# A change to a kernel

A Trainium2 kernel in raw Bass. Each change is traced through the code before it is run; then its result is given, and at the end why.

## The inputs

From the reference program:

~~~python
D_MODEL = 1024
BATCH = 1
SEQ = 512
DEPTH = 2
DEC_BATCH = 8
DEC_SEQ = 8
PAST_LEN = 1024
PAGE_SIZE = 128
HEAD_DIM = 64
GLA_HEADS = D_MODEL // 256
GLA_DV = 64
GLA_DK = 32
GLA_RANK = 16
GLA_TAU = 16.0
HGRN_HEADS = D_MODEL // 256
HGRN_DK = 64
HGRN_DV = 64
ATT_HEADS = D_MODEL // 128
DILATED_GROUPS = ((128, 1), (512, 4), (2048, 16))
WINDOW_MAX = 2048
ROT_DIM = HEAD_DIM // 4
ROPE_THETA = 500000.0
CHUNK = 64
D_FF = 2816
N_EXPERTS = 8
TOP_K = 2
D_FF_EXPERT = 1408
EPS = 1e-6
MIX_WIDTH = GLA_HEADS * GLA_DV + HGRN_HEADS * HGRN_DV + ATT_HEADS * HEAD_DIM
IN_SPLITS = (
    GLA_HEADS * GLA_DK,
    GLA_HEADS * GLA_DK,
    GLA_HEADS * GLA_DV,
    GLA_RANK,
    GLA_HEADS * GLA_DV,
    HGRN_HEADS * HGRN_DK,
    HGRN_HEADS * HGRN_DK,
    HGRN_HEADS * HGRN_DV,
    HGRN_HEADS * HGRN_DV,
    ATT_HEADS * HEAD_DIM,
    ATT_HEADS * HEAD_DIM,
    ATT_HEADS * HEAD_DIM,
)
N_IN = sum(IN_SPLITS)
N_DENSE = (DEPTH + 1) // 2
N_MOE = DEPTH // 2
~~~

The reference program's inputs, by name, type and shape:

~~~text
x_prompt: float32 [1, 512, 1024]
x_sample: float32 [8, 8, 1024]
state_gla: float32 [2, 8, 4, 32, 64]
state_hgrn: float32 [2, 8, 4, 64, 64]
cache_k_win: float32 [2, 8, 1024, 8, 64]
cache_v_win: float32 [2, 8, 1024, 8, 64]
norm_mix_g: float32 [2, 1024]
w_in: float32 [2, 1024, 3344]
gla_w_gate_up: float32 [2, 16, 128]
gla_b_gate: float32 [2, 128]
gla_norm_g: float32 [2, 64]
hgrn_lb_logits: float32 [2, 256]
hgrn_norm_g: float32 [2, 64]
attn_q_norm_g: float32 [2, 64]
attn_k_norm_g: float32 [2, 64]
w_out: float32 [2, 1024, 1024]
norm_ffn_g: float32 [2, 1024]
ffn_w_gate: float32 [1, 1024, 2816]
ffn_w_up: float32 [1, 1024, 2816]
ffn_w_down: float32 [1, 2816, 1024]
moe_w_router: float32 [1, 1024, 8]
moe_w_gate: float32 [1, 8, 1024, 1408]
moe_w_up: float32 [1, 8, 1024, 1408]
moe_w_down: float32 [1, 8, 1408, 1024]
~~~

## The kernel

This version passes the check below. Parts that the changes do not touch are left out, as marked.

~~~python
from contextlib import ExitStack
import numpy as np
import concourse.bass as bass
from concourse import mybir
F32 = mybir.dt.float32
F32R = mybir.dt.float32r
U32 = mybir.dt.uint32
ALU = mybir.AluOpType
ACT = mybir.ActivationFunctionType
AX = mybir.AxisListType
P = 128
D_MODEL, SEQ, DEPTH, NB, DEC, PAST = 1024, 512, 2, 8, 8, 1024
NS = NB * DEC
T = SEQ + NS
HALF = T // 2
KC = D_MODEL // P
TT = SEQ // P
EPS = 1e-6
HEADS_A = HEADS_B = 4
DK_A, DK_B, DV, DH = 32, 64, 64, 64
# ... lines 21 to 23 left out
FE = 11
EXPERTS = (2, 8)
# ... lines 26 to 28 left out
R = 6
SLOT = FE * P
# ... lines 31 to 48 left out
NFEAT = sum(HAS_W)
NV = 8
U_IN = NV + NFEAT
U_OUT = KC
U_EXP = 2 * FE + KC
RING0 = [0, U_IN + U_OUT + EXPERTS[0] * U_EXP]
NVU = NV - 2
UD0 = [0, NVU + U_OUT + EXPERTS[0] * U_EXP]
UD_ITEMS = UD0[1] + NVU + U_OUT
# ... lines 58 to 64 left out
N_ROW = 1 + SUB
ITEM_AT = {x: n for n, x in enumerate(ITEMS)}
CAP = 160
N_EXP = 8
# ... lines 69 to 86 stand in the diff
          ("mask8", NS), ("ident", P), ("bones", P),
          ("rot", P), ("reset", T), ("maskb", NB), ("riota", 8), ("before", P), ("slots", MAX_ITEMS), ("tokens", TT + 1), ("heads4", 4), ("heads2", 2),
          ("to_row", P + BLK - 1), ("of_row16", P), ("of_row8", NS)]
COFF, _o = {}, 0
# ... lines 91 to 160 left out
    return np.ascontiguousarray(np.concatenate([c[n].astype(np.float32) for n, _ in CONSTS], 1))
def build(nc, d):
    ctx = ExitStack()
    with ctx:
        def sb(name, cols):
            return ctx.enter_context(nc.sbuf_tensor(name, [P, cols], F32))
        def sem(name):
            return ctx.enter_context(nc.semaphore(name))
        def tiles(ap, n):
            return ap.rearrange("p (n t) -> p n t", n=n)
        X = tiles(sb("residual", KC * T), KC)
        ring = tiles(sb("weight_ring", R * SLOT), R)
        C = sb("constants", NCONST)
        const = {n: C[:, o:o + w] for n, (o, w) in COFF.items()}
# ... lines 175 to 178 left out
        item_tab = ctx.enter_context(nc.sbuf_tensor("item_table", [1, MAX_ITEMS + 2], mybir.dt.int32))
        N_LIN, N_SCR = 13 * T, 12736
        N_PROJ = 7 * T
        with ExitStack() as over:
            over.enter_context(nc.sbuf_tensor("below_proj_1", [P, (TT + 1) * D_MODEL + N_LIN], F32))
            Ph = tiles(over.enter_context(nc.sbuf_tensor("proj_in_hi", [P, KC * T], F32R)), KC)
            over.enter_context(nc.sbuf_tensor("below_proj_2", [P, 8 * T + N_PROJ], F32))
            Pl = tiles(over.enter_context(nc.sbuf_tensor("proj_in_lo", [P, KC * T], F32R)), KC)
            Uh, Ul = (tiles(over.enter_context(nc.sbuf_tensor(n, [P, 2 * 1024], F32R)), 2) for n in ("proj_weights_hi", "proj_weights_lo"))
        with ExitStack() as over:
            Hh, Hl = (tiles(over.enter_context(nc.sbuf_tensor(n, [P, KC * T], F32R)), KC) for n in ("ffn_in_hi", "ffn_in_lo"))
# ... lines 190 to 195 stand in the diff
        G = tiles(LIN[:, 9 * T:13 * T], 4)
        H = tiles(sb("normed_or_mixed", KC * T), KC)
        mix = H
        qk_ = sb("attn_qk", 8 * T)
        QK = tiles(qk_, 8)
        SCR = sb("scratch", N_SCR)
# ... lines 202 to 204 left out
        def carve(base, *sizes):
            out, o = [], 0
            for s in sizes:
                out.append(base[:, o:o + s])
                o += s
            return out
# ... lines 211 to 241 left out
        S = H[:, 4:8, :].rearrange("p a t -> p (a t)")[:, 0:CT * 4 * DV].rearrange("p (c k v) -> p c k v", c=CT, k=4)
# ... lines 243 to 255 left out
        N_STEP = TT * (AH // 2)
        PTs = tiles(pt_, 2)
        Os = LIN[:, 7168:7168 + P]
        Qs = LIN[:, 6144:7168].rearrange("p (b h q) -> p b h q", b=NB, h=4)
# ... lines 260 to 278 stand in the diff
        xd = nc.dram_tensor("normed_rows", (T + CAP, D_MODEL), F32, kind="Internal").ap()
        tab = nc.dram_tensor("slot_table", ((MAX_ITEMS + 1) * CAP, 2), U32, kind="Internal").ap()
        ps = ctx.enter_context(nc.psum_tensor("ps", [P, 8, 512], F32))
        def pair(k):
# ... lines 283 to 285 left out
        router_in = sem("router_in")
        x_in, c_in, rest_in, w_land = [sem(f"x_in{i}") for i in range(4)], sem("vectors_in"), sem("consts_in"), [sem(f"weights_in{i}") for i in range(R)]
        s0_in = [sem("gla_state_in"), sem("hgrn_state_in")]
        piece_in = [sem(f"cache_piece_in{i}") for i in range(NPC)]
        stored_s, shifted = sem("states_out"), sem("caches_shifted")
        stored_kv = sem("new_kv_out")
        lb_exp, lb_ready, eps_ready, kt_zero = (sem(n) for n in ("lb_exp", "lb_ready", "eps_ready", "kt_zeroed"))
        sq_ready, sq_used, rinv_ready, h_ready = (sem(n) for n in ("sq_ready", "sq_used", "rinv_ready", "h_ready"))
        h_odd = sem("odd_h_lo_ready")
        v_ready, v_half = sem("v_ready"), sem("v_product")
        unit_done, pe_job, act_job, dve_job = (sem(n) for n in ("unit_done", "pe_job", "act_job", "dve_job"))
        out_evac = sem("out_evac")
        dch, ach = sem("dve_chain"), sem("act_chain")
        lf_abs, lf_ready = sem("lf_abs"), sem("logf_ready")
# ... lines 300 to 304 left out
        e_ready, at_done, ats_done = (sem(n) for n in (
            "in_block_rows", "in_block_spread", "in_block_spread_samples"))
        upd_done, s_ready, vbd_ready, vbd_used, supd_done, sn_ready = (sem(n) for n in (
            "upd_done", "s_ready", "vbd_ready", "vbd_used", "supd_done", "sn_ready"))
        o_done, osq_ready, oss_done, orinv_ready, mixl_ready = (sem(n) for n in (
            "o_done", "osq_ready", "oss_done", "orinv_ready", "mixl_ready"))
        sc_done, sc_free, mx_ready, p_ready, pn_ready, pt_ps, pt_ready, pv_done, mixc_ready = (sem(n) for n in (
            "sc_done", "sc_free", "mx_ready", "p_ready", "pn_ready", "pt_ps", "pt_ready", "pv_done", "mixc_ready"))
        qs_ready, spv_half, os_ready, os_turned = (sem(n) for n in ("qs_ready", "spv_half", "sample_out_ready", "sample_out_turned"))
        ssc_done, ssc_free, smx_ready, sp_ready, spt_ps, spt_ready, spv_done, smix_ready = (sem(n) for n in (
            "ssc_done", "ssc_free", "smx_ready", "sp_ready", "spt_ps", "spt_ready", "spv_done", "smix_ready"))
        sig_ready = sem("sig_ready")
        pf_ready, phi_ready, uhi_ready, u_split = (sem(n) for n in (
            "proj_float_ready", "proj_hi_ready", "proj_weights_hi_ready", "proj_weights_split"))
        hf_ready, hhi_ready, whi_ready, w_split, prod_ready, hidhi_ready, hidlo_ready = (sem(n) for n in (
            "h_float_ready", "h_hi_ready", "weights_hi_ready", "weights_split", "hidden_float", "hidden_hi", "hidden_lo"))
        xtok_ps, xtok_ready, htok_ps, htok_ready, rexp, rexp_done, chosen, ranked, coded, items_ready = (
            sem(n) for n in ("xtok_ps", "xtok_ready", "htok_ps", "htok_ready", "gate_diff", "gate_exp", "chosen", "ranked",
                             "coded", "items_ready"))
        lt_done, lt_ready, rl_done = sem("logits_by_expert"), sem("logits_by_expert_copied"), sem("logits_done")
        spare_in, xd_in, tab_in = sem("spare_rows_in"), sem("normed_rows_out"), sem("slot_table_filled")
# ... lines 326 to 334 stand in the diff
        def pf_ffn(L):
            return PF0[L] + U_OUT
        released = []
        for L in range(DEPTH):
            for half in range(2):
# ... lines 340 to 346 stand in the diff
            n = piece_order.index((b, part))
            return L * len(piece_order) + n, n % NPC
        last_piece, piece_count = {}, {}
        uses, user = [0] * NPC, [None] * NPC
        for L in range(DEPTH):
            for b, part in piece_order:
                m, slot = cache_piece(L, b, part)
# ... lines 354 to 357 left out
        def piece_landed(eng, L, b, part):
            m, slot = cache_piece(L, b, part)
            eng.wait_ge(piece_in[slot], 16 * piece_count[m])
            return pieces[slot]
        Y_FIRST = 16 * (TT + 1 + 1)
# ... lines 363 to 366 left out
        def _(sp):
# ... lines 368 to 386 left out
            for L in range(DEPTH):
# ... lines 388 to 405 left out
                for u in range(U_OUT):
# ... lines 407 to 410 left out
                    if u == R - 1:
# ... lines 412 to 417 left out
                        for at, (b, part) in enumerate(piece_order):
# ... lines 419 to 422 left out
                            m, slot = cache_piece(L, b, part)
                            if at >= NPC:
                                _, bb, pp = last_piece[m]
                                sp.wait_ge((ssc_done, ssc_done, spv_half, spv_done)[pp], L * NB + bb + 1)
                            if part < 2:
                                sp.dma_start(tiles(pieces[slot], 2), d["kcache"][L, b][:, 2 * part:2 * part + 2]).then_inc(piece_in[slot], 16)
                            else:
                                k = 4 * (part - 2)
                                sp.dma_start(tiles(pieces[slot], 4), d["vcache"][L, b][:, k:k + 4]).then_inc(piece_in[slot], 16)
# ... lines 432 to 434 left out
                with sp.Fori(0, EXPERTS[L]) as e:
                    for j in range(U_EXP):
                        s = (base_ring + j) % R
                        sp.wait_ge(unit_done, e * U_EXP + (base_ud + j - R + 1))
                        if j < 2 * FE:
                            src = d["w_gu"][bass.ds(e * (2 * FE) + j, 1)].rearrange("o p c -> (o p) c")
                            sp.dma_start(ring[:, s, 0:1024], src).then_inc(w_land[s], 16)
                            if j % 2 == 0 and j < 20:
                                shift(e * 5 + (3 + j // 4), (j // 2) % 2)
                        else:
                            src = d["w_dn"][bass.ds(e * KC + (j - 2 * FE), 1)].rearrange("o p c -> (o p) c")
# ... lines 446 to 451 stand in the diff
                sp.dma_start(d["y"][tt * P:tt * P + rows], X_tok[0:rows, tt, :]).then_inc(y_first, 16)
            for tt in range(TT + 1):
# ... lines 454 to 473 stand in the diff
        def _(pool):
            pool.wait_ge(rest_in, 16)
            for L in range(DEPTH):
                for c in range(KC):
                    pool.wait_ge(phi_ready, L * KC + c + 1)
                    nc.gpsimd.tensor_tensor(Pl[:, c, :], sq[:, c % 4, :], Ph[:, c, :], ALU.subtract).then_inc(h_ready, 1)
                for u in range(2):
                    pool.wait_ge(*released[RING0[L] + U_IN + u - R])
# ... lines 482 to 572 left out
            def load_slots(rows):
                for st, w in PART:
                    pool.dma_start(got[st][0:w], rows(st * P, w)).then_inc(rows_in, 16)
            def fetch():
                for st, w in PART:
                    nc.gpsimd.indirect_dma_start(XT[st][0:w], None, xd, by_rows(got[st][0:w, 0:1])).then_inc(x_land, 16)
            def add_rows(done):
                for st, w in PART:
                    nc.gpsimd.indirect_dma_start(d["y"], by_rows(put[st][0:w, 0:1]), YT[st][0:w], None,
                                                 compute_op=ALU.add).then_inc(done, 16)
# ... lines 583 to 590 left out
            load_slots(lambda o, w: tab[o:o + w])
            pool.wait_ge(rows_in, 32)
            pool.wait_ge(xd_in, 16 * (TT + 1))
            fetch()
# ... lines 595 to 623 stand in the diff
        @block.scalar
        def _(act):
            chain = [0]
            def link(op):
# ... lines 628 to 630 left out
            def norm(k, buf, out, wait_x, between=lambda c: None):
                for c in range(KC):
# ... lines 633 to 636 left out
                    nc.scalar.activation(buf[:, c % 4, :], X[:, c, :], ACT.Square).then_inc(sq_ready, 1)
                act.wait_ge(sq_used, KC * k + KC)
                link(nc.scalar.activation(split(out), pair(0), ACT.Ln, bias=eps_col, scale=1.0 / D_MODEL))
                nc.scalar.activation(out, out, ACT.Exp, scale=-0.5).then_inc(rinv_ready, 1)
# ... lines 641 to 644 left out
            for L in range(DEPTH):
# ... lines 646 to 663 left out
                for n in range(10):
# ... lines 665 to 668 left out
                    half, tt = n // 5, n % 5
# ... lines 670 to 674 left out
                for n, (kind, i) in enumerate(JOBS):
# ... lines 676 to 686 left out
                    src = pair((n + 1) % 4)
# ... lines 688 to 816 left out
                if L == 0:
# ... lines 818 to 821 left out
                    for e in range(EXPERTS[0]):
# ... lines 823 to 825 left out
                        for j in range(U_EXP):
# ... lines 827 to 829 left out
                            if j < 2 * FE and j % 2 == 0:
                                act.wait_ge(unit_done, e * U_EXP + (ud_ffn(0) + j + 1))
                                if i >= 2:
                                    act.wait_ge(prod_ready, e * FE + (i - 1))
                                nc.scalar.activation(split(ft[:, i % 2, :]), pair(j % 4), ACT.Silu).then_inc(sig_ready, 1)
                            elif j < 2 * FE:
                                act.wait_ge(prod_ready, e * FE + (i + 1))
                                nc.scalar.activation(hidh[:, i, :], ft[:, 2 + i % 2, :], ACT.Copy).then_inc(hidhi_ready, 1)
            for tt in range(TT + 1):
                rows = P if tt < TT else NS
                act.wait_ge(xtok_ps, tt + 1)
                k = 2 + 2 * (tt % 3)
                nc.scalar.activation(X_tok[0:rows, tt, :].rearrange("p (a c) -> p a c", a=2), ps[0:rows, k:k + 2, :],
                                     ACT.Copy).then_inc(xtok_ready, 1)
            act.wait_ge(stored_kv, 2 * 16 * (2 + 2 * NB))
            for tt in range(TT + 1):
                rows = P if tt < TT else NS
                act.wait_ge(htok_ps, tt + 1)
                k = 2 * (tt % 2)
                nc.scalar.activation(H_tok[0:rows, tt, :].rearrange("p (a c) -> p a c", a=2), ps[0:rows, 4 + k:6 + k, :],
# ... lines 850 to 890 stand in the diff
                for a in range(2):
                    op = nc.tensor.matmul(out_pair[:, a, :], w, rhs[:, a * HALF:a * HALF + HALF], start=k == 0, stop=k == kn - 1)
                return op
            def gemm3(out, w, r, k, kn):
                for n, (x, y) in enumerate(((w[0], r[0]), (w[0], r[1]), (w[1], r[0]))):
                    op = nc.tensor.matmul(out, x, y, start=k == 0 and n == 0, stop=k == kn - 1 and n == 2)
                return op
            def landed(n):
                pe.wait_ge(w_land[n % R], 16 * (n // R + 1))
                return ring[:, n % R, :]
            def split_unit(n, kn):
                L = n >= RING0[1]
                u = n - RING0[L]
                pe.wait_ge(u_split, L * U_IN + u + 1)
# ... lines 905 to 913 left out
            for L in range(DEPTH):
# ... lines 915 to 973 left out
                        nc.tensor.transpose(ps[:, 1, c * P:c * P + P], kd[:, c * P:c * P + P], const["ident"])
# ... lines 975 to 977 left out
                    nc.tensor.transpose(ps[0:NS, KDS_BANK[ct], o:o + P], kd[:, SEQ:T], const["ident"]).then_inc(kdt_ps, 1)
# ... lines 979 to 1136 left out
                                op = nc.tensor.transpose(ps[:, 4 + h, kb * P:kb * P + P], Pp[i][:, h, kb * P:kb * P + P], const["ident"])
# ... lines 1138 to 1148 left out
                            nc.tensor.transpose(ps[:, 3 + c // 4, (c % 4) * P:(c % 4) * P + P], Ps[:, q, c:PAST:8], const["ident"])
                        nc.tensor.transpose(ps[0:NS, 5, 0:P], Ps[:, q, PAST:PAST + NS], const["ident"]).then_inc(spt_ps, 1)
                    if b >= 2:
                        pe.wait_ge(os_ready, NB * L + b - 1)
                        nc.tensor.transpose(ps[:, 6 + b % 2, 0:P], Os, const["ident"]).then_inc(os_turned, 1)
# ... lines 1154 to 1200 left out
                def ffn_products(j, k, kn, w):
                    src = (Hh, Hl) if j < 2 * FE else (hidh, hidl)
# ... lines 1203 to 1264 left out
                op = nc.tensor.transpose(ps[0:rows, 2, tt * 8:tt * 8 + 8], LT[:, tt * P:tt * P + rows], const["ident"][0:8, 0:8])
# ... lines 1266 to 1270 left out
            nc.tensor.matmul(ps[:, 0, 0:40], const["before"], M, start=True, stop=True, skip_group_check=True)
            for t2 in range(TT + 1):
                n = TT + 1 - t2
                op = nc.tensor.matmul(ps[:, 0, t2 * 8 + 8:48].rearrange("p (n e) -> p n e", e=8), const["ones"],
                                      M[:, t2 * 8:t2 * 8 + 8].rearrange("p (o e) -> p o e", o=1).to_broadcast([P, n, 8]),
                                      start=False, stop=True, skip_group_check=True)
            op.then_inc(ranked, 1)
# ... lines 1278 to 1328 stand in the diff
            n_chain = [0]
            def link(op):
                op.then_inc(dch, 1)
                n_chain[0] += 1
# ... lines 1333 to 1338 left out
            v.tensor_tensor(LB[:, 26:28], l1, LB[:, 28:30], ALU.subtract).then_inc(lb_ready, 1)
# ... lines 1340 to 1355 left out
            for L in range(DEPTH):
# ... lines 1357 to 1371 left out
                for n, (kind, i) in enumerate(JOBS):
# ... lines 1373 to 1384 left out
                    src = pair((n + 1) % 4)
# ... lines 1386 to 1643 left out
            lg, eq, first, second, both, code = t3(0), t3(40), t3(95), t3(135), t3(176), t3(216)
# ... lines 1645 to 1689 left out
            of_item = RW[0:1, 320 + MAX_ITEMS * 8:320 + MAX_ITEMS * 9]
            link(v.tensor_reduce(of_item, tab, AX.X, ALU.add))
            link(v.tensor_scalar(of_item, of_item, float(N_EXP - 1), None, ALU.min))
            v.tensor_copy(item_tab[0:1, 0:MAX_ITEMS], of_item)
# ... lines 1694 to 1708 stand in the diff
        k, n = w.shape
        return f(w.reshape(k // P, P, n // P, P).transpose(2, 1, 0, 3).reshape(n // P, P, k))
    out = {"consts": shape_constants()}
    no_slots = np.zeros(((MAX_ITEMS + 1) * CAP, 2), np.uint32)
# ... lines 1713 to 1731 left out
    out["w_out"] = np.stack([unit(i["w_out"][L]) for L in range(DEPTH)])
    half = FE * P
    gates, ups, downs = [], [], []
    for h in range(2):
# ... lines 1736 to 1745 stand in the diff
    out["lb_logits"] = f(i["hgrn_lb_logits"].reshape(DEPTH, 2, P).transpose(2, 0, 1).reshape(P, 4))
    cols = []
    for L in range(DEPTH):
        cols += [i["norm_mix_g"][L].reshape(KC, P).T, i["norm_ffn_g"][L].reshape(KC, P).T, i["gla_b_gate"][L].reshape(P, 1)]
# ... lines 1750 to 1786 left out
~~~

## The check

Each version is built for the chip and then run in the instruction-level simulator with its race detector on. The run must end, and the outputs must be finite and agree with the reference within bounds. A version can fail by a data race, a semaphore race, a deadlock, NaN or inf, wrong values, a read of memory that it has not written, or a refusal by the build. The simulator fills memory that was never written with NaN and refuses most reads of bytes that still belong to an earlier tile. The race detector takes semaphore waits and drains, with what follows from them, as order. Queue order serves between TensorE's matmuls and transposes, except in the row-tile case below; on another engine it does not order a compute instruction's write after an earlier compute instruction's read, whatever the distance. It also counts as data races, when nothing orders them, two engines on one PSUM bank and 32-partition quadrant, reads included; two matmuls from different row tiles of one tiling mode into one bank and quadrant; and two Pool instructions in which different Q7 cores both read or both write the same 16 partitions, the cores being counted from each operand's start partition. A wait on an engine's compute instruction covers its earlier compute instructions. Most reads of SBUF or PSUM bytes last written under another tensor's name are refused, padding included.

## Change 1, to the kernel above

~~~diff
--- before.py
+++ after.py
@@ -69,18 +69,19 @@
 PER_EXP = -(-T // CAP)
 MAX_ITEMS = N_EXP + 2 * T // CAP
 CAP2 = CAP - P
-UNITS = []
-for _f in range(FE + 1):
-    if _f < FE:
-        UNITS += [("gate", _f), ("up", _f)]
-    if _f >= 1:
-        UNITS.append(("down", _f - 1))
-U_ITEM = len(UNITS)
+CH = FE * P // 4
+HID = 2 * CH
+TURNED = (range(0, HID // P), range(HID // P, FE))
+U_FIRST = 2 * KC + len(TURNED[0])
+U_BODY = 2 * KC + FE
+NR = 9
+NW = 3
+assert U_BODY % NR == 0 and U_FIRST % NW == 0 and (U_BODY - U_FIRST) % R == 0
+UNIT_WIDTH = [4 * CH] * KC + [D_MODEL] * len(TURNED[1]) + [4 * CH] * KC + [D_MODEL] * len(TURNED[0])
+FIRST_WIDTH = UNIT_WIDTH[0:KC] + UNIT_WIDTH[KC + len(TURNED[1]):]
 NSPLIT = 3
 AHEAD = 2
 assert U_EXP % NSPLIT == 0
-UNIT_AT = {u: n for n, u in enumerate(UNITS)}
-SLOT_USES = [len(range(s, U_ITEM, R)) for s in range(R)]
 CT = 3
 CT_HEADS = (4, 2, 2)
 CONSTS = [("ones", P), ("lnc", SEQ), ("smask", PAST), ("smask_new", NB * NS), ("cos", T), ("sin", T), ("mask16", P),
@@ -190,6 +191,12 @@
             hidh, hidl = (tiles(over.enter_context(nc.sbuf_tensor(n, [P, FE * T], F32R)), FE) for n in ("hidden_hi", "hidden_lo"))
             ft = tiles(over.enter_context(nc.sbuf_tensor("ffn_temps", [P, 4 * T], F32)), 4)
             Wh, Wl = (tiles(over.enter_context(nc.sbuf_tensor(n, [P, NSPLIT * SLOT], F32R)), NSPLIT) for n in ("weights_hi", "weights_lo"))
+        with ExitStack() as over:
+            over.enter_context(nc.sbuf_tensor("below_expert_1", [P, (TT + 1) * D_MODEL + N_LIN + KC * T + 64], F32))
+            HTh, HTl = (tiles(over.enter_context(nc.sbuf_tensor(n, [P, FE * P], F32R)), FE) for n in ("hidden_turned_hi", "hidden_turned_lo"))
+            over.enter_context(nc.sbuf_tensor("below_expert_2", [P, 8 * T - 64 - 2 * FE * P], F32))
+            EWh, EWl = (tiles(over.enter_context(nc.sbuf_tensor(n, [P, NW * SLOT], F32R)), NW) for n in ("expert_weights_hi", "expert_weights_lo"))
+            Xh, Xl = (tiles(over.enter_context(nc.sbuf_tensor(n, [P, KC * P], F32R)), KC) for n in ("item_in_hi", "item_in_lo"))
         V = tiles(sb("values", (TT + 1) * D_MODEL), TT + 1)
         LIN = sb("linear", N_LIN)
         Q, K, B = (tiles(LIN[:, i * 3 * T:(i + 1) * 3 * T], 3) for i in range(3))
@@ -260,19 +267,26 @@
         sqf = tiles(LIN[:, 4096:4096 + 4 * T], 4)
         rinv_f = LIN[:, 4096 + 4 * T:4096 + 5 * T]
         H_tok = V
-        xg_, hidg_, tg_, yt_ = carve(SCR, KC * CAP, FE * CAP, 2 * CAP, KC * CAP)
-        Xg, hidg, tg, Yt = tiles(xg_, KC), tiles(hidg_, FE), tiles(tg_, 2), tiles(yt_, KC)
+        x_few = tiles(SCR[:, 2 * NW * SLOT + 2 * KC * P:2 * NW * SLOT + 2 * KC * P + KC * CAP2], KC)
+        ht_few = tiles(qk_[:, 64 + 2 * FE * P:64 + 2 * FE * P + FE * CAP2], FE)
+        FEW_AT = HID // P * CAP2 + CAP2
+        hid_rows = [LIN[0:w, n * FE * P:(n + 1) * FE * P] for n, w in enumerate((P, CAP - P))]
+        gate_a, gate_b, gate_few = carve(LIN[:, 2 * FE * P:2 * FE * P + 3 * CH], CH, CH, CH)
         X_tok = tiles(LIN[:, 0:(TT + 1) * D_MODEL], TT + 1)
         XT = [H_tok[:, st, :] for st in range(2)]
         RW = LIN[:, 5120:5120 + 512]
         WRT = LIN[:, 7040:7104]
         LT = LIN[0:8, 5696:5696 + T]
         h_ = H.rearrange("p a t -> p (a t)")
+        x_ = X.rearrange("p a t -> p (a t)")
+        first_slot = (RING0[1] + U_IN + U_OUT) % R
+        by_use = [ring[:, (first_slot + q) % R, :] for q in range(R)] + [x_[:, q * SLOT:q * SLOT + SLOT] for q in range(NR - R)]
+        slots = [by_use[(q + U_FIRST) % NR] for q in range(NR)]
         YT = [h_[:, st * D_MODEL:(st + 1) * D_MODEL] for st in range(2)]
         slot_of = qk_[:, 0:16].bitcast(U32)
         pick_f = qk_[:, 16:16 + 4 * (TT + 1)].rearrange("p (r t c) -> p r t c", r=2, c=2)
         pick_u = qk_[:, 16:16 + 4 * (TT + 1)].bitcast(U32).rearrange("p (r t c) -> p r t c", r=2, c=2)
-        got = [qk_[:, 40 + 2 * st:42 + 2 * st].bitcast(U32) for st in range(2)]
+        got, kept = ([qk_[:, o + 2 * st:o + 2 + 2 * st].bitcast(U32) for st in range(2)] for o in (40, 48))
         put = [qk_[:, 44 + 2 * st:46 + 2 * st].bitcast(U32) for st in range(2)]
         slot_w = [qk_[:, 45 + 2 * st:46 + 2 * st] for st in range(2)]
         PART = ((0, P), (1, CAP2))
@@ -326,9 +340,13 @@
         y_first, y_added, last_added = sem("residual_rows_out"), sem("item_rows_added"), sem("last_item_rows_added")
         pool_at = sem("pool_program_at")
         rows_in, x_land, put_ready = sem("item_slots_in"), sem("item_rows_in"), sem("item_slots_kept")
-        silu_ready, hid_ready, yt_ready, ytok_ps, ytok_ready = (sem(n) for n in (
-            "silu_ready", "hid_ready", "yt_ready", "ytok_ps", "ytok_ready"))
-        xg_ps, xg_ready = sem("item_rows_turned"), sem("item_in_ready")
+        ew_in = [sem(f"expert_unit_in{q}") for q in range(NR)]
+        ew_hi, ew_split = sem("expert_unit_hi"), sem("expert_unit_split")
+        silu_ready, hid_ready, ht_ps, ht_hi, ht_ready = (sem(n) for n in (
+            "gates_ready", "hidden_rows_ready", "hidden_in_psum", "hidden_rounded", "hidden_split"))
+        xg_ps, xg_hi, xg_ready = sem("item_rows_turned"), sem("item_rounded"), sem("item_split")
+        xg_few, hid_few = sem("item_few_rows_copied"), sem("hidden_few_rows_copied")
+        ytok_ready = sem("item_out_rows")
         block = ctx.enter_context(nc.Block())
         def ud_ffn(L):
             return UD0[L] + NVU + U_OUT
@@ -340,7 +358,17 @@
                 released += [(unit_done, UD0[L] + 3 * half + u + 1) for u in range(3)] + [(v_half, 10 * L + 5 * half + 5)]
             released += [(pe_job, L * NJ + n + 1) for n in range(NJ) if HAS_W[n]]
             released += [(unit_done, UD0[L] + NVU + u + 1) for u in range(U_OUT + (EXPERTS[0] * U_EXP if L == 0 else 0))]
-        landings = [len(range(s, len(released), R)) for s in range(R)]
+        def item_unit(before, j):
+            return j if before is None else before * U_BODY + (U_FIRST + j)
+        def unit_slot(before, j):
+            return (j + NR - U_FIRST % NR if before is None else j) % NR
+        def unit_landed(eng, before, j):
+            q = unit_slot(before, j)
+            if before is None:
+                eng.wait_ge(ew_in[q], 16 * ((j + NR - U_FIRST % NR) // NR + (q >= NR - U_FIRST % NR)))
+            else:
+                eng.wait_ge(ew_in[q], before * (16 * U_BODY // NR) + 16 * ((U_FIRST + NR - U_FIRST % NR) // NR + j // NR + (q >= NR - U_FIRST % NR)))
+            return slots[q]
         piece_order = [(b - (part >= 2), part) for b in range(NB + 1) for part in range(4)
                        if 0 <= b - (part >= 2) < NB]
         def cache_piece(L, b, part):
@@ -446,6 +474,26 @@
                             sp.dma_start(ring[:, s, :], src).then_inc(w_land[s], 16)
             sp.wait_ge(unit_done, UD0[1] + NVU + 1)
             sp.dma_start(WRT, d["w_router"]).then_inc(router_in, 16)
+            def load_unit(before, j, kind, src):
+                n = item_unit(before, j)
+                if before is None and j < R:
+                    sp.wait_ge(unit_done, UD_ITEMS - R + j + 1)
+                elif before is None and j < NR:
+                    sp.wait_ge(xtok_ps, TT + 1)
+                    sp.wait_ge(h_ready, 4 * KC)
+                else:
+                    sp.wait_ge(unit_done, n + (UD_ITEMS - (NR - 1)))
+                w = 4 * CH if kind == "gu" else D_MODEL
+                q = unit_slot(before, j)
+                sp.dma_start(slots[q][:, 0:w], src.rearrange("o p c -> (o p) c")).then_inc(ew_in[q], 16)
+            def gate_up_rows(before, j0, x, half):
+                for k in range(KC):
+                    load_unit(before, j0 + k, "gu", d["w_gu_moe"][bass.ds(x * (2 * KC) + (half * KC + k), 1)])
+            def down_rows(before, j0, x, half):
+                for m, f in enumerate(TURNED[half]):
+                    load_unit(before, j0 + m, "dn", d["w_dn_moe"][bass.ds(x * FE + f, 1)])
+            for k in range(R):
+                load_unit(None, k, "gu", d["w_gu_moe"][k:k + 1])
             for tt in range(TT + 1):
                 rows = P if tt < TT else NS
                 sp.wait_ge(xtok_ready, tt + 1)
@@ -454,20 +502,24 @@
                 rows = P if tt < TT else NS
                 sp.wait_ge(htok_ready, tt + 1)
                 sp.dma_start(xd[tt * P:tt * P + rows], H_tok[0:rows, tt, :]).then_inc(xd_in, 16)
-            sp.wait_ge(unit_done, UD_ITEMS)
+            for k in range(R, KC):
+                load_unit(None, k, "gu", d["w_gu_moe"][k:k + 1])
+            for k in range(KC):
+                load_unit(None, KC + k, "gu", d["w_gu_moe"][KC + k:KC + k + 1])
+            for m, f in enumerate(TURNED[0]):
+                load_unit(None, 2 * KC + m, "dn", d["w_dn_moe"][f:f + 1])
             sp.wait_ge(items_ready, 1)
-            n_items = sp.value_load(item_tab[0:1, MAX_ITEMS:MAX_ITEMS + 1], min_val=N_EXP, max_val=MAX_ITEMS)
-            with sp.Fori(0, n_items) as i:
-                x = sp.value_load(item_tab[0:1, bass.ds(i, 1)], min_val=0, max_val=N_EXP - 1)
-                for j, (kind, f) in enumerate(UNITS):
-                    s = j % R
-                    last = j - R if j >= R else max(range(s, U_ITEM, R)) - U_ITEM
-                    sp.wait_ge(unit_done, i * U_ITEM + (UD_ITEMS + last + 1))
-                    if kind == "down":
-                        src = d["w_dn_moe"][bass.ds(x * FE + f, 1)]
-                    else:
-                        src = d["w_gu"][bass.ds(x * (2 * FE) + (EXPERTS[0] * 2 * FE + 2 * f + (kind == "up")), 1)]
-                    sp.dma_start(ring[:, s, 0:1024], src.rearrange("o p c -> (o p) c")).then_inc(w_land[s], 16)
+            last_item = sp.value_load(item_tab[0:1, MAX_ITEMS + 1:MAX_ITEMS + 2], min_val=N_EXP - 1, max_val=MAX_ITEMS - 1)
+            with sp.Fori(0, last_item) as before:
+                xp = sp.value_load(item_tab[0:1, bass.ds(before, 1)], min_val=0, max_val=N_EXP - 1)
+                x = sp.value_load(item_tab[0:1, bass.ds(before + 1, 1)], min_val=0, max_val=N_EXP - 1)
+                gate_up_rows(before, 0, x, 0)
+                down_rows(before, KC, xp, 1)
+                gate_up_rows(before, KC + len(TURNED[1]), x, 1)
+                down_rows(before, 2 * KC + len(TURNED[1]), x, 0)
+            for m, f in enumerate(TURNED[1]):
+                g = (N_EXP - 1) * FE + f
+                load_unit(last_item, m, "dn", d["w_dn_moe"][g:g + 1])
             sp.wait_ge(shifted, 16 * 2 * DEPTH * NB)
             sp.wait_ge(last_added, 32)
         @block.gpsimd
@@ -595,29 +647,32 @@
             pool.wait_ge(y_first, Y_FIRST)
             pool.wait_ge(items_ready, 1)
             last_item = pool.value_load(item_tab[0:1, MAX_ITEMS + 1:MAX_ITEMS + 2], min_val=N_EXP - 1, max_val=MAX_ITEMS - 1)
-            def item(i, before):
+            def keep_slots(i, before):
                 if before is not None:
-                    pool.wait_ge(x_land, i * 32 + 32)
-                    pool.wait_ge(ytok_ready, i)
-                    pool.sem_inc(pool_at, 1)
-                    add_rows(y_added)
-                    pool.wait_ge(y_added, before * 32 + 32)
-                    pool.sem_inc(pool_at, 1)
-                else:
-                    pool.wait_ge(x_land, 32)
+                    for st, w in PART:
+                        nc.gpsimd.tensor_copy(put[st][0:w], kept[st][0:w])
                 for st, w in PART:
-                    op = nc.gpsimd.tensor_copy(put[st][0:w], got[st][0:w])
+                    op = nc.gpsimd.tensor_copy(kept[st][0:w], got[st][0:w])
                 op.then_inc(put_ready, 1)
                 pool.wait_ge(put_ready, i + 1)
+            def item(i, before):
+                pool.wait_ge(x_land, i * 32 + 32)
+                keep_slots(i, before)
                 load_slots(lambda o, w: tab[bass.ds(i * CAP + (CAP + o), w)])
                 pool.wait_ge(rows_in, i * 32 + 64)
                 pool.wait_ge(xg_ps, i + 1)
                 pool.sem_inc(pool_at, 1)
                 fetch()
+                if before is not None:
+                    pool.wait_ge(ytok_ready, i)
+                    pool.sem_inc(pool_at, 1)
+                    add_rows(y_added)
+                    pool.wait_ge(y_added, before * 32 + 32)
             item(0, None)
             with pool.Fori(0, last_item) as before:
                 item(before + 1, before)
             pool.wait_ge(x_land, last_item * 32 + 64)
+            keep_slots(last_item + 1, last_item)
             pool.wait_ge(ytok_ready, last_item + 1)
             pool.sem_inc(pool_at, 1)
             add_rows(last_added)
@@ -850,41 +905,67 @@
                                      ACT.Copy).then_inc(htok_ready, 1)
             act.wait_ge(rexp, 1)
             nc.scalar.activation(RW[:, 80:85], RW[:, 80:85], ACT.Exp).then_inc(rexp_done, 1)
-            def copy_xg(count):
+            def round_unit(before, j, w):
+                slot = unit_landed(act, before, j)
+                if not (before is None and j < NW):
+                    act.wait_ge(unit_done, item_unit(before, j) + (UD_ITEMS - NW + 1))
+                nc.scalar.activation(EWh[:, j % NW, 0:w], slot[:, 0:w], ACT.Copy).then_inc(ew_hi, 1)
+            for j in range(NW):
+                round_unit(None, j, FIRST_WIDTH[j])
+            def copy_in(count):
                 act.wait_ge(xg_ps, count)
-                for k in range(0, KC, 3):
-                    m = min(3, KC - k)
-                    op = nc.scalar.activation(Xg[:, k:k + m, :], ps[:, 5 + k // 3, 0:m * CAP].rearrange("p (k s) -> p k s", k=m), ACT.Copy)
-                op.then_inc(xg_ready, 1)
-            def copy_tok(count):
-                act.wait_ge(ytok_ps, count)
-                act.wait_ge(put_ready, count)
-                for (st, w), bank in zip(PART, (5, 0)):
-                    op = nc.scalar.activation(YT[st][0:w].rearrange("p (a c) -> p a c", a=2), ps[0:w, bank:bank + 2, :], ACT.Copy,
-                                              scale=slot_w[st][0:w])
+                for b in range(2):
+                    nc.scalar.activation(Xh[:, 4 * b:4 * b + 4, :], tiles(ps[:, 3 + b, :], 4), ACT.Copy).then_inc(xg_hi, 1)
+                nc.scalar.activation(x_few, tiles(ps[:, 2, FEW_AT:FEW_AT + KC * CAP2], KC), ACT.Copy).then_inc(xg_few, 1)
+            def copy_out(count):
+                act.wait_ge(put_ready, count + 1)
+                nc.scalar.activation(YT[0].rearrange("p (a c) -> p a c", a=2), ps[:, 5:7, :], ACT.Copy, scale=slot_w[0])
+                for c in range(4):
+                    r = slice(32 * c, 32 * c + 32)
+                    op = nc.scalar.activation(YT[1][0:CAP2, 256 * c:256 * c + 256], ps[r, 7, 0:256], ACT.Copy, scale=slot_w[1][0:CAP2])
                 op.then_inc(ytok_ready, 1)
-            def item(i, before):
-                for f in range(FE):
-                    act.wait_ge(unit_done, i * U_ITEM + (UD_ITEMS + UNIT_AT[("up", f)] + 1))
-                    if f >= 2:
-                        act.wait_ge(hid_ready, i * FE + (f - 1))
-                    nc.scalar.activation(tg[:, f % 2, :], ps[:, 3 + f % 2, 0:CAP], ACT.Silu).then_inc(silu_ready, 1)
-                    if f == 0 and before is not None:
-                        copy_tok(i)
-                act.wait_ge(unit_done, i * U_ITEM + (UD_ITEMS + UNIT_AT[("up", FE - 1)] + 1))
-                copy_xg(i + 2)
-                act.wait_ge(unit_done, i * U_ITEM + (UD_ITEMS + U_ITEM))
-                for k in range(0, KC, 3):
-                    m = min(3, KC - k)
-                    op = nc.scalar.activation(Yt[:, k:k + m, :], ps[:, k // 3, 0:m * CAP].rearrange("p (k s) -> p k s", k=m), ACT.Copy)
-                op.then_inc(yt_ready, 1)
-            copy_xg(1)
+            def gates(before, j):
+                act.wait_ge(unit_done, item_unit(before, j) + (UD_ITEMS + 1))
+                nc.scalar.activation(gate_a, ps[:, 0, 0:CH], ACT.Silu).then_inc(silu_ready, 1)
+                nc.scalar.activation(gate_b, ps[:, 1, 0:CH], ACT.Silu).then_inc(silu_ready, 1)
+                nc.scalar.activation(gate_few[0:DH], ps[0:DH, 4, 0:CH], ACT.Silu).then_inc(silu_ready, 1)
+            def copy_hidden(step, half):
+                act.wait_ge(ht_ps, step + 1)
+                for b in range(2):
+                    f = TURNED[half][4 * b:4 * b + 4]
+                    nc.scalar.activation(HTh[:, f[0]:f[-1] + 1, :], tiles(ps[:, b, 0:len(f) * P], len(f)), ACT.Copy).then_inc(ht_hi, 1)
+                f = TURNED[half]
+                nc.scalar.activation(ht_few[:, f[0]:f[-1] + 1, :], tiles(ps[:, 2, 0:len(f) * CAP2], len(f)), ACT.Copy).then_inc(hid_few, 1)
+            def item(before):
+                first = before is None
+                i = 0 if first else before + 1
+                n_units, n_prev = (U_FIRST, 0) if first else (U_BODY, len(TURNED[1]))
+                gated = (KC - 1, 2 * KC + n_prev - 1)
+                turned = (KC - 1 if first else KC + 1, 2 * KC + n_prev + 1)
+                for j in range(n_units):
+                    if j in gated:
+                        gates(before, j)
+                    w = (FIRST_WIDTH if first else UNIT_WIDTH) + UNIT_WIDTH
+                    round_unit(before, j + NW, w[j + NW])
+                    if j in turned:
+                        half = turned.index(j)
+                        copy_hidden(i * 2 + half, half)
+                        if half:
+                            copy_in(i + 2)
+                    if j == KC + n_prev - 1 and not first:
+                        copy_out(i)
+            copy_in(1)
+            act.wait_ge(y_first, Y_FIRST)
             act.wait_ge(items_ready, 1)
             last_item = act.value_load(item_tab[0:1, MAX_ITEMS + 1:MAX_ITEMS + 2], min_val=N_EXP - 1, max_val=MAX_ITEMS - 1)
-            item(0, None)
+            item(None)
             with act.Fori(0, last_item) as before:
-                item(before + 1, before)
-            copy_tok(last_item + 1)
+                item(before)
+            for m in range(len(TURNED[1])):
+                if m + NW < len(TURNED[1]):
+                    round_unit(last_item, m + NW, D_MODEL)
+            act.wait_ge(unit_done, item_unit(last_item, len(TURNED[1]) - 1) + (UD_ITEMS + 1))
+            copy_out(last_item + 1)
         @block.tensor
         def _(pe):
             def gemm(out_pair, w, rhs, k, kn):
@@ -1278,51 +1359,76 @@
             def gather(count):
                 pe.wait_ge(x_land, count * 32)
                 for k in range(KC):
-                    o = (k % 3) * CAP
-                    nc.tensor.transpose(ps[:, 5 + k // 3, o:o + P], XT[0][:, k * P:k * P + P], const["ident"])
+                    nc.tensor.transpose(ps[:, 3 + k // 4, k % 4 * P:k % 4 * P + P], XT[0][:, k * P:k * P + P], const["ident"])
                 for k in range(KC):
-                    o = (k % 3) * CAP
-                    op = nc.tensor.transpose(ps[:, 5 + k // 3, o + P:o + CAP], XT[1][0:CAP2, k * P:k * P + P], const["ident"][0:CAP2, 0:CAP2])
+                    o = FEW_AT + k * CAP2
+                    op = nc.tensor.transpose(ps[:, 2, o:o + CAP2], XT[1][0:CAP2, k * P:k * P + P], const["ident"][0:CAP2, 0:CAP2])
                 op.then_inc(xg_ps, 1)
-            def transpose_out(count):
-                pe.wait_ge(yt_ready, count)
+            PASSES = ((0, 0), (0, 1), (1, 0))
+            def rows_by_weights(before, j, x, few, outs, few_out, first, last):
+                pe.wait_ge(ew_split, item_unit(before, j) + 1)
+                w, whole = [t[:, j % NW, :] for t in (EWh, EWl)], slots[unit_slot(before, j)]
+                c = few_out.shape[-1]
+                for o, out in outs:
+                    for n, (a, b) in enumerate(PASSES):
+                        nc.tensor.matmul(out, x[a], w[b][:, o:o + out.shape[-1]], start=first and n == 0, stop=last and n == 2)
+                for m in range(4):
+                    op = nc.tensor.matmul(few_out[32 * m:32 * m + 32], few, whole[:, m * c:m * c + c], start=first, stop=last)
+                op.then_inc(unit_done, 1)
+            def gate_up(before, j0):
                 for k in range(KC):
-                    nc.tensor.transpose(ps[:, 5 + k // 4, (k % 4) * P:(k % 4) * P + P], Yt[:, k, 0:P], const["ident"])
-                for k in range(KC):
-                    op = nc.tensor.transpose(ps[0:CAP2, k // 4, (k % 4) * P:(k % 4) * P + P], Yt[:, k, P:CAP], const["ident"])
-                op.then_inc(ytok_ps, 1)
-            def item(i, before):
-                pe.wait_ge(xg_ready, i + 1)
-                for j, (kind, f) in enumerate(UNITS):
-                    s = j % R
-                    if kind == "down" and f == 0 and before is not None:
-                        pe.wait_ge(ytok_ready, i)
-                    if (kind, f) == ("down", KC):
+                    rows_by_weights(before, j0 + k, [x[:, k, :] for x in (Xh, Xl)], x_few[:, k, :],
+                                    [(c * CH, ps[:, c, 0:CH]) for c in range(4)], ps[:, 4, 0:CH], k == 0, k == KC - 1)
+            def down(before, j, f):
+                rows_by_weights(before, j, [x[:, f, :] for x in (HTh, HTl)], ht_few[:, f, :],
+                                [(512 * n, ps[:, 5 + n, :]) for n in range(2)], ps[:, 7, 0:256], f == 0, f == FE - 1)
+            def turn_hidden(step, half):
+                pe.wait_ge(hid_ready, step + 1)
+                for k, f in enumerate(TURNED[half]):
+                    nc.tensor.transpose(ps[:, k // 4, k % 4 * P:k % 4 * P + P], hid_rows[0][:, f * P:f * P + P], const["ident"])
+                for k, f in enumerate(TURNED[half]):
+                    op = nc.tensor.transpose(ps[:, 2, k * CAP2:k * CAP2 + CAP2], hid_rows[1][:, f * P:f * P + P], const["ident"][0:CAP2, 0:CAP2])
+                op.then_inc(ht_ps, 1)
+            def item(before):
+                first = before is None
+                i = 0 if first else before + 1
+                pe.wait_ge(xg_ready, i * 2 + 2)
+                pe.wait_ge(xg_few, i + 1)
+                if not first:
+                    pe.wait_ge(ht_ready, before * 4 + 4)
+                    pe.wait_ge(hid_few, before * 2 + 2)
+                gate_up(before, 0)
+                j = KC
+                if not first:
+                    for m, f in enumerate(TURNED[1]):
+                        if m == 2:
+                            turn_hidden(i * 2, 0)
+                        down(before, j + m, f)
+                    j += len(TURNED[1])
+                else:
+                    turn_hidden(0, 0)
+                pe.wait_ge(ht_ready, i * 4 + 2)
+                pe.wait_ge(hid_few, i * 2 + 1)
+                gate_up(before, j)
+                j += KC
+                if not first:
+                    pe.wait_ge(ytok_ready, i)
+                for m, f in enumerate(TURNED[0]):
+                    if m == 2:
+                        turn_hidden(i * 2 + 1, 1)
                         gather(i + 2)
-                    pe.wait_ge(w_land[s], i * (16 * SLOT_USES[s]) + 16 * (landings[s] + j // R + 1))
-                    w = ring[:, s, 0:1024].rearrange("p (k c) -> p k c", k=KC)
-                    if kind != "down":
-                        if f >= 2:
-                            pe.wait_ge(hid_ready, i * FE + (f - 1))
-                        o = CAP * (kind == "up")
-                        for k in range(KC):
-                            op = nc.tensor.matmul(ps[:, 3 + f % 2, o:o + CAP], w[:, k, :], Xg[:, k, :], start=k == 0, stop=k == KC - 1)
-                    else:
-                        pe.wait_ge(hid_ready, i * FE + (f + 1))
-                        for k in range(KC):
-                            op = nc.tensor.matmul(ps[:, k // 3, (k % 3) * CAP:(k % 3) * CAP + CAP], w[:, k, :], hidg[:, f, :],
-                                                  start=f == 0 and k % 3 == 0, stop=f == FE - 1, skip_group_check=True)
-                    op.then_inc(unit_done, 1)
-                    if (kind, f) == ("up", 0) and before is not None:
-                        transpose_out(i)
+                    down(before, j + m, f)
             idle_products(100, 1)
             gather(1)
             pe.wait_ge(items_ready, 1)
             last_item = pe.value_load(item_tab[0:1, MAX_ITEMS + 1:MAX_ITEMS + 2], min_val=N_EXP - 1, max_val=MAX_ITEMS - 1)
-            item(0, None)
+            item(None)
             with pe.Fori(0, last_item) as before:
-                item(before + 1, before)
-            transpose_out(last_item + 1)
+                item(before)
+            pe.wait_ge(ht_ready, last_item * 4 + 4)
+            pe.wait_ge(hid_few, last_item * 2 + 2)
+            for m, f in enumerate(TURNED[1]):
+                down(last_item, m, f)
         @block.vector
         def _(dve):
             v = nc.vector
@@ -1694,15 +1800,60 @@
             v.tensor_copy(item_tab[0:1, MAX_ITEMS:MAX_ITEMS + 1], upto[0:1, 7:8])
             v.tensor_scalar(item_tab[0:1, MAX_ITEMS + 1:MAX_ITEMS + 2], upto[0:1, 7:8], -1.0, None, ALU.add).then_inc(items_ready, 1)
             dve.wait_ge(coded, 1)
+            for j in range(NW):
+                q = unit_slot(None, j)
+                dve.wait_ge(ew_hi, j + 1)
+                v.tensor_tensor(EWl[:, j, :], slots[q], EWh[:, j, :], ALU.subtract).then_inc(ew_split, 1)
             dve.wait_ge(items_ready, 1)
             last_item = dve.value_load(item_tab[0:1, MAX_ITEMS + 1:MAX_ITEMS + 2], min_val=N_EXP - 1, max_val=MAX_ITEMS - 1)
-            def item(i):
-                for f in range(FE):
-                    dve.wait_ge(silu_ready, i * FE + (f + 1))
-                    v.tensor_tensor(hidg[:, f, :], tg[:, f % 2, :], ps[:, 3 + f % 2, CAP:2 * CAP], ALU.mult).then_inc(hid_ready, 1)
-            item(0)
+            def remainder(before, j, w):
+                q = unit_slot(before, j)
+                dve.wait_ge(ew_hi, item_unit(before, j) + 1)
+                v.tensor_tensor(EWl[:, j % NW, 0:w], slots[q][:, 0:w], EWh[:, j % NW, 0:w], ALU.subtract).then_inc(ew_split, 1)
+            def hidden(step, half):
+                o = half * HID
+                few = hid_rows[1]
+                dve.wait_ge(silu_ready, step * 3 + 1)
+                v.tensor_tensor(hid_rows[0][:, o:o + CH], ps[:, 2, 0:CH], gate_a, ALU.mult)
+                dve.wait_ge(silu_ready, step * 3 + 2)
+                v.tensor_tensor(hid_rows[0][:, o + CH:o + HID], ps[:, 3, 0:CH], gate_b, ALU.mult)
+                dve.wait_ge(silu_ready, step * 3 + 3)
+                v.tensor_tensor(few[:, o:o + CH], ps[64:96, 4, 0:CH], gate_few[0:32], ALU.mult)
+                v.tensor_tensor(few[:, o + CH:o + HID], ps[96:128, 4, 0:CH], gate_few[32:64], ALU.mult).then_inc(hid_ready, 1)
+            def hidden_remainder(step, half):
+                for b in range(2):
+                    f = TURNED[half][4 * b:4 * b + 4]
+                    dve.wait_ge(ht_hi, step * 2 + b + 1)
+                    v.tensor_tensor(HTl[:, f[0]:f[-1] + 1, :], tiles(ps[:, b, 0:len(f) * P], len(f)), HTh[:, f[0]:f[-1] + 1, :],
+                                    ALU.subtract).then_inc(ht_ready, 1)
+            def in_remainder(count):
+                for b in range(2):
+                    dve.wait_ge(xg_hi, count * 2 + b - 1)
+                    v.tensor_tensor(Xl[:, 4 * b:4 * b + 4, :], tiles(ps[:, 3 + b, :], 4), Xh[:, 4 * b:4 * b + 4, :],
+                                    ALU.subtract).then_inc(xg_ready, 1)
+            def item(before):
+                first = before is None
+                i = 0 if first else before + 1
+                n_units, n_prev = (U_FIRST, 0) if first else (U_BODY, len(TURNED[1]))
+                gated = (KC - 1, 2 * KC + n_prev - 1)
+                turned = (KC - 1 if first else KC + 1, 2 * KC + n_prev + 1)
+                for j in range(n_units):
+                    if j in gated:
+                        hidden(i * 2 + gated.index(j), gated.index(j))
+                    w = (FIRST_WIDTH if first else UNIT_WIDTH) + UNIT_WIDTH
+                    remainder(before, j + NW, w[j + NW])
+                    if j in turned:
+                        half = turned.index(j)
+                        hidden_remainder(i * 2 + half, half)
+                        if half:
+                            in_remainder(i + 2)
+            in_remainder(1)
+            item(None)
             with dve.Fori(0, last_item) as before:
-                item(before + 1)
+                item(before)
+            for m in range(len(TURNED[1])):
+                if m + NW < len(TURNED[1]):
+                    remainder(last_item, m + NW, D_MODEL)
 def lay_inputs(i):
     f = np.ascontiguousarray
     def unit(w):
@@ -1736,10 +1887,10 @@
         gates.append(i["ffn_w_gate"][0][:, h * half:(h + 1) * half])
         ups.append(i["ffn_w_up"][0][:, h * half:(h + 1) * half])
         downs.append(i["ffn_w_down"][0][h * half:(h + 1) * half])
-    gates += list(i["moe_w_gate"][0])
-    ups += list(i["moe_w_up"][0])
     out["w_gu"] = np.concatenate([np.stack([unit(g), unit(u)], 1).reshape(2 * FE, P, D_MODEL) for g, u in zip(gates, ups)], 0)
     out["w_dn"] = np.concatenate([unit(w) for w in downs], 0)
+    moe = np.stack([i["moe_w_gate"][0].reshape(N_EXP, KC, P, 2, HID), i["moe_w_up"][0].reshape(N_EXP, KC, P, 2, HID)], 4)
+    out["w_gu_moe"] = f(moe.transpose(0, 3, 1, 2, 4, 5).reshape(N_EXP * 2 * KC, P, 2 * HID))
     out["w_dn_moe"] = f(i["moe_w_down"][0].reshape(N_EXP * FE, P, D_MODEL))
     out["w_router"] = f(i["moe_w_router"][0].reshape(KC, P, 8).transpose(1, 0, 2).reshape(P, 64))
     out["w_up"] = f(i["gla_w_gate_up"].transpose(1, 0, 2).reshape(RANK, DEPTH * P))
~~~

### Trace

1. The diff, hunk by hunk.
- Constants: `UNITS` goes; CH=352, HID=704, TURNED = 0..4 and 5..10, U_FIRST=21, U_BODY=27, NR=9, NW=3.
- New F32R overlays: HTh/HTl on `qk_`, EWh/EWl and Xh/Xl on `SCR`. New views: x_few, ht_few, hid_rows, gate_*, nine weight `slots` (six in the ring, three in X), and `kept` at qk_ columns 48 to 51.
- Semaphores: ew_in[9], ew_hi, ew_split, ht_*, xg_hi, xg_few, hid_few. The functions item_unit, unit_slot and unit_landed are added.
- SP: units loaded through `load_unit`, the first item ahead of the loop.
- Pool: `keep_slots`, a two-stage put/kept.
- ACT: rounding, copy_in, copy_out, gates, copy_hidden.
- PE: rows-by-weights products in banks 0 to 4 and 5 to 7, hidden transposes in banks 0 to 2, gather in banks 3, 4 and 2.
- DVE: remainders and hidden products. Host: the w_gu_moe layout.

2. Constants and layout. FE*P=1408. The asserts hold: 27%9=0, 21%3=0, 6%6=0. `UNIT_WIDTH` has 8+6+8+5=27 entries and `FIRST_WIDTH` 8+13=21. The overlay before HTh is 5*1024+N_LIN+KC*T+64, which is V, LIN, H and 64 columns of qk_. HTh and HTl take 2816, the filler 8T-64-2816, so EWh starts at SCR. EWh/EWl take 8448, Xh/Xl 2048 and x_few 256: 10752 of 12736. ht_few ends at 64+2816+352=3232 of 4608. The slot words below column 64 stay clear. Closed.

3. Do the slots and landing counts agree? Unit 0 has q=(0+9-3)%9=6, and `slots[6]`=by_use[27%9]=by_use[0]. Its wait is 16*(6//9+1)=16. Unit 3 has q=0 and waits 16. In the body, j=0 is unit 21 with q=0. Slot 0 was used by units 3 and 12, and the wait is 16*(27//9)=48, the third landing. Body j=6 has q=6 and waits 64; its earlier uses are units 0, 9 and 18, so this is the fourth. Each trip adds 48=16*27/9.
Reloading unit n waits `unit_done` for n+UD_ITEMS-8, which is unit n-9 done. PE took that unit after `ew_split`, hence after both ACT and DVE had read the slot. Closed.

4. Are the hidden values right? The host row for one half is gate 704 then up 704. Banks 0 to 3 get columns 0, 352, 704 and 1056, so bank 2 pairs with gate_a and bank 3 with gate_b. The few rows put the same four pieces at partitions 0, 32, 64 and 96 of bank 4. `ps[64:96, 4, 0:CH], gate_few[0:32]` and `ps[96:128, ...], gate_few[32:64]` pair correctly. Each DVE product has one PSUM and one SBUF input, so the Trainium skill's hang clause about two SBUF inputs does not apply. Half 0 yields 704 columns and turns 640; half 1 turns 640 to 1407. Closed.

5. Rounded weights. ACT rounds unit j+3 after `unit_done` covers unit j, the previous user of EWh slot j%3. DVE's write of EWl follows `ew_hi`, which is later still. Closed.

6. Bank 2 near the second half's turn. PE at m==2 runs
`turn_hidden(i * 2 + 1, 1)` and then `gather(i + 2)`.
turn_hidden writes banks 0, 1 and bank 2 columns 0:192 (6*32), then increments `ht_ps`. gather waits only `pe.wait_ge(x_land, count * 32)`, writes banks 3 and 4, then writes `ps[:, 2, o:o + CAP2]` from FEW_AT=5*32+32=192 up to 448.
ACT, after `act.wait_ge(ht_ps, step + 1)`, copies banks 0 and 1, then
`nc.scalar.activation(ht_few..., tiles(ps[:, 2, 0:len(f) * CAP2], len(f)), ACT.Copy).then_inc(hid_few, 1)`.
The columns are disjoint, but both are bank 2 on all four quadrants. Does anything order them?

7. First trip with numbers: i=0, half 1. PE finishes down units 16 and 17, runs turn_hidden(1,1) so ht_ps=2, then gather(2) on x_land>=64. ACT at j=17 has first rounded unit 20, which waits for unit 17 done; that precedes the turn. It then waits ht_ps>=2. `copy_in(2)` and its xg_ps wait come after the copy of ht_few, so ACT is not held until gather ends.
In the other direction, PE's next `hid_few` wait is in the following item or the tail, after gather. x_land 64 comes from a Pool fetch that waited for rows_in, put_ready and xg_ps>=1, none of which carries hid_few=2. The ACT read and the PE write are unordered. The Trainium skill's PSUM page says a different address in the same bank and quadrant still collides. This is a data race in every item.

8. Pool `keep_slots(1, 0)`, the first with `before` set. It issues `tensor_copy(put[st]..., kept[st]...)` for st 0 and 1, then `tensor_copy(kept[st]..., got[st]...)`. The later copy overwrites kept, which the earlier one reads, and no wait stands between. `put_ready` is incremented only by the last copy. Pool queue order does not order a write after an earlier read under this check. A second race, although each core handles the same 16 partitions in both copies.

9. Other Pool and output order. `put` is rewritten only after y_added (0*32+32 after the first add) was awaited in the previous item. copy_out(i) waits put_ready i+1, which keep_slots(i) gives after that same y_added, so YT is not overwritten under the scatter. Banks 5 to 7 are restarted at f==0 after `ytok_ready` i. Closed.

10. Other PSUM sharing. The half-1 turn waits `hid_ready`, which covers DVE's reads of banks 2 to 4 and, through silu_ready, ACT's reads of 0, 1 and 4. So gather into banks 3 and 4 is clear. Hidden copies by ACT and DVE on banks 0 and 1 are chained: DVE reads bank b after ht_hi for b, while ACT goes on to the other bank. Few-row matmuls sit in different column tiles with K=128, so no row tiles conflict. `gate_up` restarts after ht_ready and hid_few. Closed.

11. Deadlock? For gather(2), Pool needs only xg_ps>=1, then rows_in. ytok_ready is awaited after the fetch, so PE is not held by its own later work. ACT's copy_out(1) needs put_ready 2, which keep_slots(1) gives once x_land reaches 64. No cycle is found.

12. Weighing. Two unordered pairs stand: bank 2 between the gather transposes and ACT's ht_few copy, met already in the first item, and Pool's rewriting of `kept`, met from the second item on. Both lack ordering on every schedule. No refusal, hang or wrong arithmetic was found ahead of them. The forecast is a data race, first on PSUM bank 2 or on `kept`.

Verdict before the run: it fails with a data race (chance of passing: 4 in 100).

### Result

The version failed with a data race.

~~~text
RaceCondition: Single-core race (core 0)
WRITE(attn_qk) without proper synchronization with prior op READ(attn_qk) which is Pool instruction #256, but this WRITE is only synchronized with Pool instructions through #251.
Prior Instruction I-1603 :  PL TensorCopy wait:S[item_rows_in]>=R[Pool_tmp_1600] out=[dt.uint32@attn_qk_set+44:[[4608, 128], [1, 2]]] in=[dt.uint32@attn_qk_set+48:[[4608, 128], [1, 2]]] 
Current Instruction I-1605 :  PL TensorCopy out=[dt.uint32@attn_qk_set+48:[[4608, 128], [1, 2]]] in=[dt.uint32@attn_qk_set+40:[[4608, 128], [1, 2]]] 
~~~

## Trying a fix

Step 8 found it: I-1603 reads `kept[0]` at attn_qk+48 into `put[0]` (+44), and I-1605 rewrites +48 from `got[0]` (+40), synchronized only through #251, not #256. The repair needs a completion wait between them; step 7's bank 2 race needs a `hid_few` wait.

~~~diff
--- before.py
+++ after.py
@@ -651,9 +651,11 @@
                 if before is not None:
                     for st, w in PART:
-                        nc.gpsimd.tensor_copy(put[st][0:w], kept[st][0:w])
+                        op = nc.gpsimd.tensor_copy(put[st][0:w], kept[st][0:w])
+                    op.then_inc(put_ready, 1)
+                    pool.wait_ge(put_ready, i * 2)
                 for st, w in PART:
                     op = nc.gpsimd.tensor_copy(kept[st][0:w], got[st][0:w])
                 op.then_inc(put_ready, 1)
-                pool.wait_ge(put_ready, i + 1)
+                pool.wait_ge(put_ready, i * 2 + 1)
             def item(i, before):
                 pool.wait_ge(x_land, i * 32 + 32)
@@ -919,5 +921,5 @@
                 nc.scalar.activation(x_few, tiles(ps[:, 2, FEW_AT:FEW_AT + KC * CAP2], KC), ACT.Copy).then_inc(xg_few, 1)
             def copy_out(count):
-                act.wait_ge(put_ready, count + 1)
+                act.wait_ge(put_ready, count * 2 + 1)
                 nc.scalar.activation(YT[0].rearrange("p (a c) -> p a c", a=2), ps[:, 5:7, :], ACT.Copy, scale=slot_w[0])
                 for c in range(4):
@@ -1417,4 +1419,5 @@
                     if m == 2:
                         turn_hidden(i * 2 + 1, 1)
+                        pe.wait_ge(hid_few, i * 2 + 2)
                         gather(i + 2)
                     down(before, j + m, f)
~~~

`put_ready` is 1 after item 0 and gains 2 per later call: 2i after the moves into `put`, 2i+1 after the refill. Pool and `copy_out` wait for exactly those. The second `copy_hidden` of item i brings `hid_few` to 2i+2 and needs only the finished turn and down unit m=1, so PE's new wait closes bank 2 without a cycle. No semaphore or space is added. A fault hidden in later items or left-out lines is the remaining risk. Chance of passing: 77 in 100.

The patched version passed the check.

The pass confirms that the Pool pair is ordered; no run had the Pool waits without the `hid_few` wait, so the need for that wait is not shown, and nothing ran on a chip. The patch orders both pairs. For the Pool pair, whose cores already keep the order, the added wait only satisfies the check. The PE wait orders the bank 2 accesses, but it also holds the transposes into banks 3 and 4; it could stand before those into bank 2. "needs only the finished turn and down unit m=1" is false: `round_unit` also waits for the landing of unit j + 3.

## Why change 1 failed

The deciding rule is the check's own: outside TensorE, queue order does not order a compute instruction's write after an earlier compute instruction's read. Before the change each item copied `got` straight into `put`, and the load that refilled `got` waited for `put_ready`; no Pool copy overwrote what another had just read.

On a chip this pair looks harmless. The Trainium skill's GPSIMD page has a core begin the next instruction after finishing its own share of the last, and both copies start at the same partition, so each core has read its `kept` words before overwriting them. Here only the checker objects.

The trace in hindsight. Step 8 decided it, and it holds: the missing wait, and the same cores serving both copies. Step 11's "Pool needs only xg_ps>=1, then rows_in" is inexact: the code waits for `put_ready`, then `rows_in`, then `xg_ps`. The verdict does not turn on it.

The second fault, in steps 6 and 7, is ACT's read of bank 2 for `ht_few` beside the gather's transposes into bank 2. The first run stopped on the Pool pair, so it neither confirms nor clears this, and the patched version carries both waits, so its pass does not either. In the failing version the printed waits leave it unordered. Unlike the Pool pair, a PSUM bank conflict would matter on a chip by the Trainium skill's PSUM page. The first result settles only which of step 12's two races the check reported.

To carry over. When a change adds a second staging buffer on Pool, or on any engine other than TensorE, check each compute instruction's write to a buffer that an earlier compute instruction on that same engine reads: this check wants the two ordered by a semaphore wait or a drain, or by what follows from one, even where each core keeps its own order.
